# A change to a kernel

A Trainium2 kernel in raw Bass. Each change is traced through the code before it is run; then its result is given, and at the end why.

## The inputs

From the reference program:

~~~python
D_MODEL = 1024
BATCH = 1
SEQ = 1024
DEPTH = 2
D_CONV = 512
CONV_WIDTH = 31
N_HEADS = 8
D_HEAD_OUT = 64
D_ATTN = N_HEADS * D_HEAD_OUT
D_MIX = D_CONV + D_ATTN
Q_LORA = 256
KV_LORA = 128
N_IDX_HEADS = 8
D_IDX = 64
TOPK_MAX = 256
N_BUCKETS = 32
MAX_DISTANCE = 128
Q_BLOCK = 128
EPS = 1e-6
SPLIT_SIZES = (D_CONV, D_CONV, D_CONV, Q_LORA, KV_LORA, D_IDX, N_IDX_HEADS, D_ATTN)
D_IN_PROJ = sum(SPLIT_SIZES)
DEPTH_2 = 1
D_RG = D_MODEL
RG_BLOCK_W = 256
RG_BLOCKS = D_RG // RG_BLOCK_W
CONV_W = 4
RG_C = 8.0
HG_EXPAND = 128
HG_HEADS = D_MODEL // HG_EXPAND
HG_DK = HG_EXPAND
HG_DV = D_MODEL // HG_HEADS
HG_CHUNK = 32
F_MIN = 1e-30
D_FF = 4 * D_MODEL
NORM_EPS = 1e-6
SPLIT_SIZES_2 = (D_RG, D_RG, HG_HEADS * HG_DK, HG_HEADS * HG_DK, HG_HEADS * HG_DV, HG_HEADS * HG_DV, D_MODEL, D_MODEL)
D_IN = sum(SPLIT_SIZES_2)
SPLIT_POINTS = tuple(np.cumsum(SPLIT_SIZES_2)[:-1].tolist())
_drawn_inputs = setup_inputs
def setup_inputs(seed=0):
    out = dict(first_inputs(seed))
    for name, value in second_inputs(seed + 1).items():
        if name != "x":
            out[name + "_2"] = value
    return out
def setup_inputs(seed=0):
    import zlib
    import numpy as np
    out = dict(_drawn_inputs(seed))
    spreads = {}
    factors = {'conv_b': 2.841,
     'conv_ln_b': 3.891,
     'q_norm_g': 3.692,
     'norm_mix_2': 3.859,
     'b_r_2': 55.567,
     'b_i_2': 28.669,
     'hg_norm_2': 23.253,
     'norm_mlp_2': 12.406,
     'norm_final_2': 7.409,
     'conv_b_2': 5.228}
    for name, (base, spread) in spreads.items():
        noise = np.random.default_rng([zlib.crc32(name.encode()), seed]).standard_normal(out[name].shape)
        drawn = base * np.exp(spread * noise) if base else spread * noise
        out[name] = __import__('jax').numpy.asarray(drawn.astype(out[name].dtype))
    for name, factor in factors.items():
        out[name] = (out[name] * factor).astype(out[name].dtype)
    return out
~~~

## The kernel

This version passes the check below. Parts that the changes do not touch are left out, as marked.

~~~python
from contextlib import ExitStack
import concourse.bass as bass
import concourse.mybir as mybir
import numpy as np
F32, BF16, I32 = mybir.dt.float32, mybir.dt.bfloat16, mybir.dt.int32
ALU, ACT, AX = mybir.AluOpType, mybir.ActivationFunctionType, mybir.AxisListType
P = 128
DC = 512
T = 1024
NT = T // P
D = 1024
KT = D // P
# ... lines 13 to 28 left out
CHUNKS = [(l, c) for l in range(LAYERS) for c in L_CHUNKS]
# ... lines 30 to 33 left out
CHUNK_AT = {c: n for n, c in enumerate(CHUNKS)}
# ... lines 35 to 46 left out
    big = 16 + (np.log(nf / np.float32(16)) / np.float32(np.log(8.0)) * np.float32(16)).astype(np.int32)
# ... lines 48 to 63 left out
def build(nc, ap, events):
    ctx = ExitStack()
    with ctx:
# ... lines 67 to 76 left out
        s_conv_act = ctx.enter_context(nc.semaphore("conv_act"))
        s_conv_dve = ctx.enter_context(nc.semaphore("conv_dve"))
# ... lines 79 to 83 left out
        s_gemm = ctx.enter_context(nc.semaphore("gemm"))
# ... lines 85 to 127 left out
        s_w_split = ctx.enter_context(nc.semaphore("w_split"))
# ... lines 129 to 135 left out
        s_xnew = ctx.enter_context(nc.semaphore("xnew"))
        s_yr = ctx.enter_context(nc.semaphore("yr"))
        s_y_half = ctx.enter_context(nc.semaphore("y_half"))
        s_y_tok = ctx.enter_context(nc.semaphore("y_tok"))
        s_ya = ctx.enter_context(nc.semaphore("ya"))
        s_ya_hi = ctx.enter_context(nc.semaphore("ya_hi"))
        s_ya_lo = ctx.enter_context(nc.semaphore("ya_lo"))
# ... lines 143 to 146 left out
        def mark(sem, *what, by=1):
            counts[sem.name] = counts.get(sem.name, 0) + by
            assert (sem.name, *what) not in seen, (sem.name, what)
            seen[(sem.name, *what)] = counts[sem.name]
            return by
        def also(sem, *what):
            seen[(sem.name, *what)] = counts[sem.name]
        def when(sem, *what):
            return events[(sem.name, *what)] if events else 1
# ... lines 156 to 183 left out
        big = [psum("big0", [P, 1024]), psum("big1", [P, 1024])]
# ... lines 185 to 192 left out
        slot = {}
        def take(pe, pool, *what):
            n = turns.get(pool, 0) % len(pools[pool])
            turns[pool] = turns.get(pool, 0) + 1
            out, ids = pools[pool][n]
            if events:
                for before in dict.fromkeys(last_use[i] for i in ids if i in last_use):
                    for sem, value in events[("read", *before)]:
                        pe.wait_ge(sems[sem], value)
            for i in ids:
                last_use[i] = what
            slot[what] = n
            return out
# ... lines 206 to 209 left out
        def mm3(pe, out, a, b, start, stop):
            (ah, al), (bh, bl) = a, b
            pe.matmul(out, ah, bh, start=start, stop=False)
            pe.matmul(out, ah, bl, start=False, stop=False)
            return pe.matmul(out, al, bh, start=False, stop=stop)
        def chunk(l, name, kt):
            n = CHUNK_AT[(l, name)] % RING
            return [w[:, n, :].rearrange("p (k c) -> p k c", k=kt) for w in (w_hi, w_lo)]
        def v_(name, i, n=1):
            return vec[:, VEC[name] + i:VEC[name] + i + n]
        hT = (ht_hi, ht_lo)
# ... lines 221 to 226 left out
        ACTED = fl(4096, 4096).rearrange("p (c t) -> p c t", c=4)
# ... lines 228 to 237 left out
        LN_T = [bf(at, 4096).rearrange("p (c t) -> p c t", c=4), bf(at + 2048, 4096).rearrange("p (c t) -> p c t", c=4)]
# ... lines 239 to 241 left out
        SC = fl(at, 4224)
# ... lines 243 to 272 left out
        GB = [fl(at - 256 - 1024 - 1024 - 2048 - 4224 - 4096 + 1024 * i, 1024) for i in range(4)]
# ... lines 274 to 279 left out
        XB = [SC[:, 1024 * i:1024 * (i + 1)] for i in range(4)] + [GB[i] for i in range(4)]
# ... lines 281 to 284 left out
        S_SSQ, S_RSTD, S_SSQ2, S_RSTD2, S_GS, S_W, S_NMX = 0, 8, 16, 24, 32, 96, 160
# ... lines 286 to 328 left out
        def _(sp):
# ... lines 330 to 366 left out
            for n in range(RING, len(CHUNKS)):
# ... lines 368 to 386 left out
                for l in range(LAYERS):
                    if n == (l + 1) * len(L_CHUNKS) + 2:
# ... lines 389 to 393 left out
                        for i in range(NT):
                            sp.wait_ge(s_xnew, when(s_xnew, l, i))
                            sp.dma_start(AP_["xs"][l][i * P:(i + 1) * P, :], XB[i]).then_inc(s_x_out[i], mark(s_x_out[i], l, by=16))
# ... lines 397 to 410 left out
        def _(pool):
# ... lines 412 to 414 left out
            for n in range(len(CHUNKS)):
# ... lines 416 to 430 left out
                ins.then_inc(s_w_split, mark(s_w_split, n))
        @block.tensor
        def _(pe):
            def gemm_f(l, name, ct, key, rhs=hT, kts=KT, cols=None, pool="big", cw=256, N=T, between=None):
                w = chunk(l, name, CH // cw)
                g = take(pe, pool, *key)
                c0 = ct * P if cols is None else cols[0]
                m = P if cols is None else cols[1] - cols[0]
                for half in range(N // 512):
                    for k in range(kts):
                        ins = mm3(pe, g[0:m, half * 512:(half + 1) * 512], [x[:, k, c0:c0 + m] for x in w],
                                  [x[:, k, half * 512:(half + 1) * 512] for x in rhs], k == 0, k == kts - 1)
                    if half == 0 and between:
                        between()
                ins.then_inc(s_gemm, mark(s_gemm, *key))
            def chunk_used(l, name, sem):
                seen[("used", CHUNK_AT[(l, name)])] = (sem.name, counts[sem.name])
# ... lines 448 to 474 left out
            def transpose_x(l):
                for half in range(2):
                    for j in range(4):
                        pe.wait_ge(s_xn, when(s_xn, l, half * 4 + j))
                    for kp in range(4):
                        g = take(pe, "big", "hx", l, half, kp)
# ... lines 481 to 486 left out
                        ada_pieces(l, 1)
            def gates(l, c):
                pe.wait_ge(s_w_split, when(s_w_split, CHUNK_AT[(l, f"g{c}")]))
                gemm_f(l, f"g{c}", 0, ("g", l, 2 * c))
                gemm_f(l, f"g{c}", 1, ("g", l, 2 * c + 1))
                chunk_used(l, f"g{c}", s_gemm)
            def gates_by_token(l, c):
                pe.wait_ge(s_w_split, when(s_w_split, CHUNK_AT[(l, f"g{c + 2}")]))
                w = chunk(l, f"g{c + 2}", KT)
                for tp in range(4):
                    g = take(pe, "big", "gt", l, c, tp)
                    for j in range(2):
                        t0 = (2 * tp + j) * P
                        for k in range(KT):
                            ins = mm3(pe, g[:, j * 512:j * 512 + 256], [x[:, k, t0:t0 + P] for x in hT],
                                      [x[:, k, :] for x in w], k == 0, k == KT - 1)
                    ins.then_inc(s_gemm, mark(s_gemm, "gt", l, c, tp))
                chunk_used(l, f"g{c + 2}", s_gemm)
            def conv_in(l, name, half, ada):
                pe.wait_ge(s_w_split, when(s_w_split, CHUNK_AT[(l, f"{name}{half}")]))
                w = chunk(l, f"{name}{half}", KT)
                for jh in range(2):
                    g = take(pe, "big", name, l, half, jh)
                    for jj in range(4):
                        for k in range(KT):
                            ins = mm3(pe, g[:, jj * 256:(jj + 1) * 256], [phase(x[:, k, :], 4 * jh + jj) for x in hT], [x[:, k, :] for x in w], k == 0, k == KT - 1)
                    ins.then_inc(s_gemm, mark(s_gemm, name, l, half, jh))
                    if jh == 1:
                        chunk_used(l, f"{name}{half}", s_gemm)
                    ada_pieces(l, ada)
            def conv_turn(l, half):
                for jh in range(2):
                    pe.wait_ge(s_conv_dve, when(s_conv_dve, "glu", l, half, jh))
# ... lines 520 to 524 left out
            def conv(l, k):
                pe.wait_ge(s_w_split, when(s_w_split, CHUNK_AT[(l, f"cv{k}")]))
                pe.wait_ge(s_conv_dve, when(s_conv_dve, "pad", l))
                pe.wait_ge(s_conv_dve, when(s_conv_dve, "x_lo", l, conv_groups(k)[-1] // 4))
                w = [x[:, 0:3 * LAGS * P].rearrange("p (g d c) -> p g d c", g=3, d=LAGS) for x in (w_hi[:, CHUNK_AT[(l, f"cv{k}")] % RING, :], w_lo[:, CHUNK_AT[(l, f"cv{k}")] % RING, :])]
                g = take(pe, "c", "cv", l, k)
                for i, grp in enumerate(conv_groups(k)):
                    for d in range(LAGS):
                        ins = mm3(pe, g[:, i * P:(i + 1) * P], [x[:, grp, LAGS - 1 - d:LAGS - 1 - d + P] for x in XG], [x[:, i, d, :] for x in w], d == 0, d == LAGS - 1)
                ins.then_inc(s_gemm, mark(s_gemm, "cv", l, k))
                chunk_used(l, f"cv{k}", s_gemm)
            def normed_turn(l):
                pe.wait_ge(s_conv_act, when(s_conv_act, "ln_z", l, PH - 1))
                for ct in range(4):
                    for ih in range(2):
                        g = take(pe, "c", "zt", l, ct, ih)
# ... lines 541 to 558 stand in the diff
                for half in range(2):
                    for j, s in enumerate(srcs):
                        ins = pe.matmul(g[:, half * 512:(half + 1) * 512], ones, s[:, half * 512:(half + 1) * 512],
                                        start=j == 0, stop=j == len(srcs) - 1)
                ins.then_inc(s_gemm, mark(s_gemm, *key))
            def out_proj(l, yT):
                for c in range(4):
                    pe.wait_ge(s_w_split, when(s_w_split, CHUNK_AT[(l, f"o{c}")]))
                    w = chunk(l, f"o{c}", KT)
                    for tp in range(4):
                        g = take(pe, "big", "y", l, c, tp)
                        for j in range(2):
                            t0 = (2 * tp + j) * P
                            for k in range(KT):
                                ins = mm3(pe, g[:, j * 512:j * 512 + 256], [x[:, k, t0:t0 + P] for x in yT],
# ... lines 574 to 585 left out
            for l in range(LAYERS):
                transpose_x(l)
                pe.wait_ge(s_ht_lo, when(s_ht_lo, "all", l))
                pe.wait_ge(s_w_split, when(s_w_split, CHUNK_AT[(l, "cq")]))
# ... lines 590 to 592 left out
                pe.wait_ge(s_w_split, when(s_w_split, CHUNK_AT[(l, "kvk")]))
# ... lines 594 to 600 left out
                pe.wait_ge(s_w_split, when(s_w_split, CHUNK_AT[(l, "qi")]))
# ... lines 602 to 625 left out
                for tb in range(2, NT):
                    N = (tb + 1) * P
# ... lines 628 to 651 left out
                conv(l, 6)
                conv(l, 7)
                gates_by_token(l, 0)
                conv(l, 8)
                conv(l, 9)
                conv(l, 10)
                gates_by_token(l, 1)
                normed_turn(l)
                pe.wait_ge(s_w_split, when(s_w_split, CHUNK_AT[(l, "pw2")]))
                pe.wait_ge(s_conv_dve, when(s_conv_dve, "ln_lo", l, 3))
                for n in range(4):
                    gemm_f(l, "pw2", n, ("pw2", l, n), rhs=LN_T, kts=4, cw=512)
                chunk_used(l, "pw2", s_gemm)
                pe.wait_ge(s_conv_dve, when(s_conv_dve, "yc_lo", l, 3))
                out_half(l, "c", [x[:, 0:4, :] for x in hT])
                pe.wait_ge(s_w_split, when(s_w_split, CHUNK_AT[(l, "uq")]))
                pe.wait_ge(s_w_split, when(s_w_split, CHUNK_AT[(l, "uv")]))
                uq, uv = chunk(l, "uq", 2), chunk(l, "uv", 1)
                pe.wait_ge(s_latent_dve, when(s_latent_dve, "kvtok_lo", l))
                steps = [(tb, h) for tb in range(NT) for h in range(NH)]
                def queries(tb):
                    g = take(pe, "big", "qt", l, tb)
                    for h in range(NH):
                        for k in range(2):
                            ins = mm3(pe, g[:, h * P:(h + 1) * P], [x[:, k, h * P:(h + 1) * P] for x in uq],
                                      [x[:, k, tb * P:(tb + 1) * P] for x in CQ], k == 0, k == 1)
                    ins.then_inc(s_gemm, mark(s_gemm, "qt", l, tb))
                def logits(tb, h):
                    N = (tb + 1) * P
                    pe.wait_ge(s_qt_lo, when(s_qt_lo, l, tb))
                    g = take(pe, "big", "lg", l, tb, h)
# ... lines 683 to 718 left out
                for i in range(n + 8):
# ... lines 720 to 725 left out
                    if 3 <= i < n + 5:
                        g = take(pe, "o", "o", l, i)
                    if 3 <= i < n + 3:
                        weigh(*steps[i - 3], g)
                    if 5 <= i < n + 5:
                        values(*steps[i - 5], g)
                    if 1 <= i <= n:
# ... lines 733 to 740 stand in the diff
                for c in ("xa", "f", "q"):
                    pe.wait_ge(s_w_split, when(s_w_split, CHUNK_AT[(2, f"{c}{b}")]))
                    gemm_f(2, f"{c}{b}", 0, (c, b, 0))
                    gemm_f(2, f"{c}{b}", 1, (c, b, 1))
                    chunk_used(2, f"{c}{b}", s_gemm)
                pe.wait_ge(s_w_split, when(s_w_split, CHUNK_AT[(2, f"v{b}")]))
                w = chunk(2, f"v{b}", KT)
                for tp in range(4):
                    g = take(pe, "big", "v", b, tp)
                    for j in range(2):
                        t0 = (2 * tp + j) * P
                        for k in range(KT):
                            ins = mm3(pe, g[:, j * 512:j * 512 + 256], [x[:, k, t0:t0 + P] for x in hT],
# ... lines 754 to 756 left out
                def hgrn(c, st):
                    key = (b, c, st)
                    v = VT[:, :, c * P:(c + 1) * P]
                    if st == "diag":
                        pe.wait_ge(s_read_act, when(s_read_act, "q", b, c))
                        pe.wait_ge(s_hgrn_dve, when(s_hgrn_dve, "kf0", b, c))
                        for half in range(2):
                            g = take(pe, "t", "hs", *key, half)
                            for s in range(4):
                                t0 = (half * 4 + s) * P
                                ins = pe.matmul(g[:, s * P:(s + 1) * P], KF[c][:, t0:t0 + P], QE[c][:, t0:t0 + P], start=True, stop=True)
                            ins.then_inc(s_hgrn, mark(s_hgrn, *key, half))
                    elif st == "tr":
                        pe.wait_ge(s_hgrn_dve, when(s_hgrn_dve, "lvl", b, c, 6))
                        for half in range(2):
                            g = take(pe, "t", "hs", *key, half)
                            for s in range(4):
                                t0 = (half * 4 + s) * P
# ... lines 775 to 813 left out
                for u, (c, n) in enumerate(units):
                    if c in "ri":
                        if u == 0:
                            pe.wait_ge(s_w_split, when(s_w_split, CHUNK_AT[(2, f"ri{b}")]))
# ... lines 818 to 822 left out
                    else:
                        pe.wait_ge(s_w_split, when(s_w_split, CHUNK_AT[(2, f"{c}{b}")]))
# ... lines 825 to 850 left out
        def _(act):
            def tok_norm(l, i, src, col_ssq, col_rstd, name):
                act.activation(HFW, src, ACT.Square, accum_out=s_(col_ssq + i)).then_inc(s_sq, mark(s_sq, name, l, i))
                act.wait_ge(s_sq, when(s_sq, name, l, i))
                act.activation(s_(col_rstd + i), s_(col_ssq + i), ACT.Sqrt, scale=1.0 / D, bias=s_(S_EPS)).then_inc(s_rms, mark(s_rms, name, l, i))
# ... lines 856 to 873 left out
            for l in range(LAYERS):
# ... lines 875 to 881 left out
                    act.activation(HF[k % 4], tile("big", "hx", l, half, kp)[:, 512:1024], ACT.Identity, scale=GSL[l][:, 8 + k:9 + k], bias=GSL[l][:, k:k + 1]).then_inc(s_hf_act, mark(s_hf_act, l, half, k))
# ... lines 883 to 897 left out
                    g = tile("big", "cq", l, k)
# ... lines 899 to 904 left out
                act.activation(KVSQ, tile("big", "kv", l)[:, :], ACT.Square).then_inc(s_latent_act, mark(s_latent_act, "kv_sq", l))
                act.activation(RAW, tile("big", "kv", l)[:, :], ACT.Copy).then_inc(s_latent_act, mark(s_latent_act, "kv_raw", l))
                freed(s_latent_act, "kv", l)
                act.wait_ge(s_gemm, when(s_gemm, "cqs", l))
                act.activation(SQ[:, T:2 * T], tile("big", "cqs", l)[:, :], ACT.Sqrt, scale=1.0 / 256, bias=s_(S_EPS)).then_inc(s_latent_act, mark(s_latent_act, "cq_rms", l))
                freed(s_latent_act, "cqs", l)
                act.wait_ge(s_gemm, when(s_gemm, "ki", l))
                act.activation(RB, tile("big", "ki", l)[:, :], ACT.Copy).then_inc(s_latent_act, mark(s_latent_act, "ki_raw", l))
                act.activation(KID[0], tile("big", "ki", l)[:, :], ACT.Copy).then_inc(s_latent_act, mark(s_latent_act, "ki_hi", l))
# ... lines 914 to 918 left out
                act.activation(RMS, tile("big", "kvs", l)[:, :], ACT.Sqrt, scale=1.0 / 128, bias=s_(S_EPS)).then_inc(s_latent_act, mark(s_latent_act, "kv_rms", l))
# ... lines 920 to 923 left out
                                   tile("big", "wg", l, half, jh)[:, :].rearrange("p (j g c) -> p j g c", j=4, g=16), ACT.Sigmoid).then_inc(s_read_act, mark(s_read_act, "wg", l, half, jh))
                    freed(s_read_act, "wg", l, half, jh)
                def conv_high(k):
# ... lines 927 to 931 left out
                    for q in range(PIECES):
                        c0, c1 = q * CH // PIECES, (q + 1) * CH // PIECES
                        act.activation(w_hi[:, n % RING, c0:c1], stage[:, n % RING, c0:c1], ACT.Copy).then_inc(s_cv_hi, mark(s_cv_hi, n, q))
                def conv_x(q):
# ... lines 936 to 938 left out
                    act.activation(XG[0][:, 4 * q:4 * q + 4, LAGS - 1:XW], tile("c", "xt", l, q)[:, :].rearrange("p (g m) -> p g m", g=4), ACT.Copy).then_inc(s_conv_act, mark(s_conv_act, "x_hi", l, q))
                def gate(ct):
                    act.wait_ge(s_gemm, when(s_gemm, "g", l, ct))
                    act.wait_ge(s_gemm, when(s_gemm, "xt", l, 4 * (ct // 2) + 3))
                    act.activation(GC[ct], tile("big", "g", l, ct)[:, :], ACT.Silu).then_inc(s_read_act, mark(s_read_act, "g", l, ct))
                    freed(s_read_act, "g", l, ct)
                def gate_by_token(c, tp):
                    n = c * 4 + tp
                    buf = HFW[:, n % 2 * 512:n % 2 * 512 + 512].rearrange("p (j c) -> p j c", j=2)
                    act.wait_ge(s_gemm, when(s_gemm, "gt", l, c, tp))
                    if n >= 2:
                        act.wait_ge(s_gt_out[n % 2], when(s_gt_out[n % 2], l, n - 2))
                    elif l == 0:
                        act.wait_ge(s_dve_setup, when(s_dve_setup, "gate_row", 1))
                    act.activation(buf, tile("big", "gt", l, c, tp)[:, :].rearrange("p (j c) -> p j c", j=2)[:, :, 0:256], ACT.Silu).then_inc(s_read_act, mark(s_read_act, "gt", l, c, tp))
                    freed(s_read_act, "gt", l, c, tp)
                    act.wait_ge(s_read_act, when(s_read_act, "gt", l, c, tp))
                    act.dma_start(AP_["gt"][2 * tp:2 * tp + 2, :, c * 256:(c + 1) * 256].rearrange("j p c -> p j c"), buf).then_inc(s_gt_out[n % 2], mark(s_gt_out[n % 2], l, n, by=16))
                for n in range(4):
                    act.wait_ge(s_gemm, when(s_gemm, "qi", l, n))
                    act.activation(QI[2 * n][0:64, :], tile("big", "qi", l, n)[0:64, :], ACT.Copy).then_inc(s_latent_act, mark(s_latent_act, "qi_hi", l, 2 * n))
                    act.activation(QI[2 * n + 1][64:128, :], tile("big", "qi", l, n)[64:128, :], ACT.Copy).then_inc(s_latent_act, mark(s_latent_act, "qi_hi", l, 2 * n + 1))
                act.wait_ge(s_latent_dve, when(s_latent_dve, "kv_n", l))
                act.activation(KVT[0], RAW, ACT.Copy).then_inc(s_latent_act, mark(s_latent_act, "kvt_hi", l))
                act.wait_ge(s_gemm, when(s_gemm, "kvtok", l))
                act.activation(KVK[0], tile("big", "kvtok", l)[:, :].rearrange("p (s c) -> p s c", s=NT), ACT.Copy).then_inc(s_latent_act, mark(s_latent_act, "kvtok_hi", l))
                act.wait_ge(s_latent_dve, when(s_latent_dve, "cq_lo", l, 1))
                steps = [(tb, h) for tb in TBS for h in range(NH)]
                for i, (tb, h) in enumerate(steps):
                    N = (tb + 1) * P
# ... lines 969 to 971 left out
                    act.activation(PB[i % 2][:, 0:N], tile("big", "s", l, tb, h)[:, 0:N], ACT.Relu).then_inc(s_relu, mark(s_relu, l, i))
# ... lines 973 to 1006 left out
                for tp in range(4):
                    gate_by_token(0, tp)
                conv_high(10)
                gate_by_token(1, 0)
                act.wait_ge(s_stats, when(s_stats, "var", l))
                act.activation(LRSTD, MV[:, :, 1], ACT.Sqrt, bias=s_(S_EPS)).then_inc(s_conv_act, mark(s_conv_act, "ln_rms", l))
                gate_by_token(1, 1)
                act.wait_ge(s_stats, when(s_stats, "shift", l))
                for i in range(PH):
                    act.activation(YC[:, i, :], YC[:, i, :], ACT.Identity, scale=LRSTD[:, i:i + 1], bias=LSHIFT[:, i:i + 1]).then_inc(s_conv_act, mark(s_conv_act, "ln_z", l, i))
                gate_by_token(1, 2)
                gate_by_token(1, 3)
                act.wait_ge(s_gemm, when(s_gemm, "cv", l, 10))
                for ct in range(4):
                    for ih in range(2):
                        act.wait_ge(s_gemm, when(s_gemm, "zt", l, ct, ih))
# ... lines 1023 to 1032 stand in the diff
                act.wait_ge(s_gt_out[0], when(s_gt_out[0], l, 6))
                act.wait_ge(s_gt_out[1], when(s_gt_out[1], l, 7))
                for c in range(2):
                    for tp in range(4):
                        act.wait_ge(s_gemm, when(s_gemm, "yc", l, c, tp))
                        act.activation(X_TOK[:, 2 * tp:2 * tp + 2, c * 512:(c + 1) * 512], tile("big", "yc", l, c, tp)[:, :].rearrange("p (j c) -> p j c", j=2),
                                       ACT.Copy).then_inc(s_y_half, mark(s_y_half, l, c, tp))
                        freed(s_y_half, "yc", l, c, tp)
                steps = [(tb, h) for tb in range(NT) for h in range(NH)]
                n = len(steps)
                act.wait_ge(s_conv_dve, when(s_conv_dve, "yc_lo", l, 3))
# ... lines 1044 to 1047 left out
                    act.activation(QT[tb % 2][0], tile("big", "qt", l, tb)[:, :].rearrange("p (h t) -> p h t", h=NH), ACT.Copy,
                                   scale=-float(P) ** (-0.5)).then_inc(s_qt_hi, mark(s_qt_hi, l, tb))
                queries(0)
                for i in range(n + 8):
                    if 8 <= i and steps[i - 8][1] == NH - 1:
                        tb = steps[i - 8][0]
                        act.wait_ge(s_gemm, when(s_gemm, "yt", l, tb))
                        act.activation(ht_hi[:, 4:8, tb * P:(tb + 1) * P], tile("big", "yt", l, tb)[:, 0:512].rearrange("p (c t) -> p c t", c=4), ACT.Copy).then_inc(s_ya_hi, mark(s_ya_hi, l, tb))
# ... lines 1056 to 1060 left out
                    if 2 <= i < n + 2:
                        tb, h = steps[i - 2]
                        for q0 in range(0, tb + 1, 4):
# ... lines 1064 to 1067 left out
                            act.activation(PT[h % 2][0][:, q0 * P:(q0 + m) * P], tile("t", "pt", l, tb, h, q0)[:, 0:m * P], ACT.Copy).then_inc(s_pt_hi, mark(s_pt_hi, l, tb, h, q0))
                    if 6 <= i < n + 6:
# ... lines 1070 to 1073 left out
                        act.activation(YR[tb % 2][:, h * 64:h * 64 + 64], tile("o", "o", l, i - 1)[:, P:P + 64], ACT.Copy).then_inc(s_yr, mark(s_yr, l, tb, h))
                        freed(s_yr, "o", l, i - 1)
                    if 4 <= i < n + 4:
# ... lines 1077 to 1080 left out
                        act.activation(OT[h % 2][0], tile("o", "o", l, i - 1)[:, 0:P], ACT.Copy).then_inc(s_ot_hi, mark(s_ot_hi, l, tb, h))
                    if i < n:
                        tb, h = steps[i]
                        N = (tb + 1) * P
                        act.wait_ge(s_lmax, when(s_lmax, l, tb, h))
                        if h == 0 and tb >= 2:
                            act.wait_ge(s_ya, when(s_ya, l, tb - 2))
# ... lines 1088 to 1100 stand in the diff
                for i, (half, kp) in enumerate(pairs):
                    k = 2 * kp + 1
                    act.wait_ge(s_gemm, when(s_gemm, "hx", l, half, kp))
                    if i >= 2:
                        act.wait_ge(s_ht_lo, when(s_ht_lo, l, pairs[i - 2][0], 2 * pairs[i - 2][1] + 1))
                    act.activation(HF[k % 4], tile("big", "hx", l, half, kp)[:, 512:1024], ACT.Identity, scale=GSL[l][:, 8 + k:9 + k], bias=GSL[l][:, k:k + 1]).then_inc(s_hf_act, mark(s_hf_act, l, half, k))
                    freed(s_hf_act, "hx", l, half, kp)
                    act.wait_ge(s_hf, when(s_hf, l, half, k - 1))
                    act.activation(ht_hi[:, k - 1, half * 512:(half + 1) * 512], HF[(k - 1) % 4], ACT.Copy).then_inc(s_ht_hi, mark(s_ht_hi, l, half, k - 1))
                    act.wait_ge(s_hf_act, when(s_hf_act, l, half, k))
                    act.activation(ht_hi[:, k, half * 512:(half + 1) * 512], HF[k % 4], ACT.Copy).then_inc(s_ht_hi, mark(s_ht_hi, l, half, k))
# ... lines 1112 to 1118 left out
            for b in range(4):
# ... lines 1120 to 1128 left out
                    g = tile("big", "f", b, c)
# ... lines 1130 to 1132 left out
                for c in range(2):
                    act.wait_ge(s_rg_dve, when(s_rg_dve, "xc", b, c))
                    act.activation(XS[0][:, c, :], XC[c], ACT.Copy).then_inc(s_rg_act, mark(s_rg_act, "xs_hi", b, c))
# ... lines 1136 to 1140 left out
                for tp in range(4):
                    act.wait_ge(s_gemm, when(s_gemm, "v", b, tp))
                    act.activation(VT[:, 2 * tp:2 * tp + 2, :], tile("big", "v", b, tp)[:, :].rearrange("p (j c) -> p j c", j=2)[:, :, 0:256], ACT.Copy).then_inc(s_hgrn_act, mark(s_hgrn_act, "v_in", b, tp))
                    freed(s_hgrn_act, "v", b, tp)
                def hgrn(c, st):
                    key = (b, c, st)
                    if st == "tr":
                        for half in range(2):
# ... lines 1149 to 1151 left out
                            act.activation(KT_[:, half * 512:(half + 1) * 512], tile("t", "hs", *key, half)[:, :], ACT.Copy).then_inc(s_hgrn_act, mark(s_hgrn_act, "kt", b, c, half))
                            freed(s_hgrn_act, "hs", *key, half)
                    elif st == "o":
                        for half in range(2):
# ... lines 1156 to 1160 left out
                            act.activation(OO[:, half * 512:(half + 1) * 512], g[:, :], ACT.Copy).then_inc(s_hgrn_act, mark(s_hgrn_act, "o_in", b, c, half))
# ... lines 1162 to 1234 left out
        def _(dve):
# ... lines 1236 to 1273 left out
                        g = tile("big", "hx", l, half, kp)
# ... lines 1275 to 1319 left out
            for l in range(LAYERS):
# ... lines 1321 to 1350 left out
                    dve.tensor_tensor(QI[2 * n][64:128, :], tile("big", "qi", l, n)[0:64, :], QI[2 * n][0:64, :], ALU.subtract)
                    dve.wait_ge(s_latent_act, when(s_latent_act, "qi_hi", l, 2 * n + 1))
                    dve.tensor_tensor(QI[2 * n + 1][0:64, :], tile("big", "qi", l, n)[64:128, :], QI[2 * n + 1][64:128, :], ALU.subtract).then_inc(s_latent_dve, mark(s_latent_dve, "qi_lo", l, n))
# ... lines 1354 to 1357 left out
                dve.tensor_tensor(KVK[1], tile("big", "kvtok", l)[:, :].rearrange("p (s c) -> p s c", s=NT), KVK[0], ALU.subtract).then_inc(s_latent_dve, mark(s_latent_dve, "kvtok_lo", l))
# ... lines 1359 to 1362 left out
                for i, (tb, h) in enumerate(steps):
                    N = (tb + 1) * P
# ... lines 1365 to 1388 left out
                def glu(half, jh):
# ... lines 1390 to 1392 left out
                    dve.tensor_tensor(x, tile("big", "wv", l, half, jh)[:, :].rearrange("p (j g c) -> p j g c", j=4, g=16), x, ALU.mult).then_inc(s_conv_dve, mark(s_conv_dve, "glu", l, half, jh))
                    freed(s_conv_dve, "wv", l, half, jh)
                def conv_pad():
# ... lines 1396 to 1399 left out
                    dve.memset(XG[1][:, :, 0:LAGS - 1], 0.0).then_inc(s_conv_dve, mark(s_conv_dve, "pad", l))
                def conv_x(q):
                    dve.wait_ge(s_conv_act, when(s_conv_act, "x_hi", l, q))
                    dve.tensor_tensor(XG[1][:, 4 * q:4 * q + 4, LAGS - 1:XW], tile("c", "xt", l, q)[:, :].rearrange("p (g m) -> p g m", g=4),
                                      XG[0][:, 4 * q:4 * q + 4, LAGS - 1:XW], ALU.subtract).then_inc(s_conv_dve, mark(s_conv_dve, "x_lo", l, q))
                    freed(s_conv_dve, "xt", l, q)
                def conv_out(k):
                    n = len(conv_groups(k))
                    c0, c1 = 3 * k * CG, 3 * k * CG + n * CG
                    dve.wait_ge(s_gemm, when(s_gemm, "cv", l, k))
                    dve.wait_ge(s_cb_in, when(s_cb_in, l))
                    dve.tensor_tensor(YC[:, :, c0:c1].rearrange("p i (g c) -> p g i c", g=n), tile("c", "cv", l, k)[:, 0:n * P].rearrange("p (g i c) -> p g i c", g=n, i=PH),
                                      CBROW[:, c0:c1].rearrange("p (g c) -> p g c", g=n).unsqueeze(2).broadcast_to((P, n, PH, CG)), ALU.add).then_inc(s_conv_dve, mark(s_conv_dve, "cv", l, k))
                    freed(s_conv_dve, "cv", l, k)
                def conv_stats():
                    dve.wait_ge(s_conv_dve, when(s_conv_dve, "cv", l, 10))
                    for i in range(PH):
                        ins = dve.bn_stats(STATS[:, i, :], YC[:, i, :])
                    step(ins)
                    for i in range(PH):
                        ins = dve.bn_aggr(MV[:, i, :], STATS[:, i, :])
                    ins.then_inc(s_stats, mark(s_stats, "var", l))
                def conv_shift():
                    dve.wait_ge(s_conv_act, when(s_conv_act, "ln_rms", l))
                    step(dve.reciprocal(LRSTD, LRSTD))
                    dve.wait_ge(s_stats, when(s_stats, "var", l))
                    dve.scalar_tensor_tensor(LSHIFT, MV[:, :, 0], -1.0, LRSTD, ALU.mult, ALU.mult).then_inc(s_stats, mark(s_stats, "shift", l))
                def split_normed(c):
                    dve.wait_ge(s_conv_act, when(s_conv_act, "ln_hi", l, c))
                    dve.tensor_tensor(LN_T[1][:, c, :], ACTED[:, c, :], LN_T[0][:, c, :], ALU.subtract).then_inc(s_conv_dve, mark(s_conv_dve, "ln_lo", l, c))
                def gated_convolution(n):
                    dve.wait_ge(s_gemm, when(s_gemm, "pw2", l, n))
                    dve.wait_ge(s_read_act, when(s_read_act, "g", l, n))
                    dve.tensor_tensor(GC[n], tile("big", "pw2", l, n)[:, :], GC[n], ALU.mult).then_inc(s_conv_dve, mark(s_conv_dve, "yc", l, n))
                    freed(s_conv_dve, "pw2", l, n)
                    dve.wait_ge(s_conv_act, when(s_conv_act, "yc_hi", l, n))
                    dve.tensor_tensor(ht_lo[:, n, :], GC[n], ht_hi[:, n, :], ALU.subtract).then_inc(s_conv_dve, mark(s_conv_dve, "yc_lo", l, n))
# ... lines 1437 to 1441 left out
                def beside(slot):
# ... lines 1443 to 1456 left out
                    if slot == 14:
                        conv_out(0)
                    if slot == 15:
                        conv_out(1)
                    if slot == 16:
                        glu(1, 0)
                    if slot == 18:
                        glu(1, 1)
                    if slot == 19:
                        conv_out(2)
                    if slot == 20:
                        conv_out(3)
                    if slot == 23:
                        for q in range(4, 8):
                            conv_x(q)
# ... lines 1472 to 1480 stand in the diff
                    found = smalli[:, 48:56]
                    step(dve.tensor_scalar(found[:, 0:a1 - a0], cnt[:, a0:a1], TOPK - 0.5, None, ALU.is_ge))
                    step(dve.tensor_scalar(up, fa, 31, None, ALU.arith_shift_right))
# ... lines 1484 to 1525 left out
                for j, tb in enumerate(TBS):
                    N = (tb + 1) * P
                    beside(32 + j)
                    thr = f_end[:, j:j + 1].bitcast(F32)
                    eq, run = PB[0][:, 0:N], PB[1][:, 0:N]
                    step(dve.tensor_scalar(eq, score[tb], thr, None, ALU.is_equal))
                    step(dve.tensor_tensor_scan(run, eq, eq, 0.0, ALU.add, ALU.max))
# ... lines 1533 to 1543 stand in the diff
                    gated_convolution(n)
                steps = [(tb, h) for tb in range(NT) for h in range(NH)]
                n = len(steps)
                def queries(tb):
                    dve.wait_ge(s_qt_hi, when(s_qt_hi, l, tb))
                    dve.scalar_tensor_tensor(QT[tb % 2][1], tile("big", "qt", l, tb)[:, :].rearrange("p (h t) -> p h t", h=NH), -float(P) ** (-0.5),
                                             QT[tb % 2][0], ALU.mult, ALU.subtract).then_inc(s_qt_lo, mark(s_qt_lo, l, tb))
# ... lines 1551 to 1557 left out
                for i in range(n + 8):
                    if 8 <= i and steps[i - 8][1] == NH - 1:
                        tb = steps[i - 8][0]
                        dve.wait_ge(s_ya_hi, when(s_ya_hi, l, tb))
                        dve.tensor_tensor(ht_lo[:, 4:8, tb * P:(tb + 1) * P], tile("big", "yt", l, tb)[:, 0:512].rearrange("p (c t) -> p c t", c=4), ht_hi[:, 4:8, tb * P:(tb + 1) * P], ALU.subtract).then_inc(s_ya_lo, mark(s_ya_lo, l, tb))
# ... lines 1563 to 1565 left out
                    if i < n:
                        tb, h = steps[i]
                        N = (tb + 1) * P
# ... lines 1569 to 1571 left out
                        dve.tensor_tensor_reduce(PB[h % 2][:, 0:N], tile("big", "lg", l, tb, h)[:, 0:N], mask_of(tb), 1.0, -NEG, ALU.add, ALU.min,
                                                 s_(S_NMX + h % 2)).then_inc(s_lmax, mark(s_lmax, l, tb, h))
# ... lines 1574 to 1595 left out
                def residual(i):
                    rstd("y", l, i, S_RSTD)
                    step(dve.scalar_tensor_tensor(X_TOK[:, i, :], X_TOK[:, i, :], s_(S_RSTD + i), gate_row[:, l, :], ALU.mult, ALU.mult))
                    dve.wait_ge(s_x_old[i], when(s_x_old[i], l))
                    dve.tensor_tensor(XB[i], XB[i], X_TOK[:, i, :], ALU.add).then_inc(s_xnew, mark(s_xnew, l, i))
# ... lines 1601 to 1617 stand in the diff
            dve.wait_ge(s_dve_setup, when(s_dve_setup, "lb"))
            dve.wait_ge(s_dve_setup, when(s_dve_setup, "gain", 2))
            dve.wait_ge(s_dve_setup, when(s_dve_setup, "gain", 3))
# ... lines 1621 to 1625 left out
            for b in range(4):
# ... lines 1627 to 1651 left out
                def hgrn(c, st):
# ... lines 1653 to 1676 left out
                    elif isinstance(st, int):
# ... lines 1678 to 1683 left out
                        pair = tot.rearrange("p (j two) -> p j two", two=2)
# ... lines 1685 to 1687 left out
                        dve.tensor_tensor(TOT(st + 1), pair[:, :, 0], pair[:, :, 1], ALU.mult).then_inc(s_hgrn_dve, mark(s_hgrn_dve, "tot", b, c, st))
                        dve.tensor_tensor(q[:, :, 1, :], q[:, :, 1, :], pair[:, :, 0].unsqueeze(2).broadcast_to((P, nj, h)), ALU.mult).then_inc(s_hgrn_dve, mark(s_hgrn_dve, "qe", b, c, st))
                        dve.tensor_tensor(k[:, :, 0, :], k[:, :, 0, :], pair[:, :, 1].unsqueeze(2).broadcast_to((P, nj, h)), ALU.mult).then_inc(s_hgrn_dve, mark(s_hgrn_dve, "lvl", b, c, st))
# ... lines 1691 to 1750 left out
                    dve.tensor_tensor(x, x, tile("big", "y", 2, c, tp)[:, :].rearrange("p (j c) -> p j c", j=2)[:, :, 0:256], ALU.add).then_inc(s_x_y, mark(s_x_y, c, tp))
# ... lines 1752 to 1810 left out
        for ct in range(4):
            put(l, f"g{ct}", wi[:, 1024 + ct * 256:1024 + (ct + 1) * 256] if ct < 2 else wi[:, 1992 + (ct - 2) * 256:1992 + (ct - 1) * 256])
        for half in range(2):
# ... lines 1814 to 1875 left out
~~~

## The check

Each version is built for the chip and then run in the instruction-level simulator with its race detector on. The run must end, and the outputs must be finite and agree with the reference within bounds. A version can fail by a data race, a semaphore race, a deadlock, NaN or inf, wrong values, a read of memory that it has not written, or a refusal by the build. The simulator fills memory that was never written with NaN and refuses most reads of bytes that still belong to an earlier tile. The race detector takes semaphore waits and drains, with what follows from them, as order. Queue order serves between TensorE's matmuls and transposes, except in the row-tile case below; on another engine it does not order a compute instruction's write after an earlier compute instruction's read, whatever the distance. It also counts as data races, when nothing orders them, two engines on one PSUM bank and 32-partition quadrant, reads included; two matmuls from different row tiles of one tiling mode into one bank and quadrant; and two Pool instructions in which different Q7 cores both read or both write the same 16 partitions, the cores being counted from each operand's start partition. A wait on an engine's compute instruction covers its earlier compute instructions. Most reads of SBUF or PSUM bytes last written under another tensor's name are refused, padding included.

## Change 1, to the kernel above

~~~diff
--- before.py
+++ after.py
@@ -541,18 +541,20 @@
                         for i in range(4):
                             ins = pe.transpose(g[:, i * P:(i + 1) * P], YC[:, 4 * ih + i, ct * P:(ct + 1) * P], ident)
                         ins.then_inc(s_gemm, mark(s_gemm, "zt", l, ct, ih))
+            def out_tile(l, part, yT, c, tp):
+                w = chunk(l, f"o{part}{c}", 4)
+                g = take(pe, "big", "y" + part, l, c, tp)
+                for j in range(2):
+                    t0 = (2 * tp + j) * P
+                    for k in range(4):
+                        ins = mm3(pe, g[:, j * 512:(j + 1) * 512], [x[:, k, t0:t0 + P] for x in yT],
+                                  [x[:, k, :] for x in w], k == 0, k == 3)
+                ins.then_inc(s_gemm, mark(s_gemm, "y" + part, l, c, tp))
             def out_half(l, part, yT):
                 for c in range(2):
                     pe.wait_ge(s_w_split, when(s_w_split, CHUNK_AT[(l, f"o{part}{c}")]))
-                    w = chunk(l, f"o{part}{c}", 4)
                     for tp in range(4):
-                        g = take(pe, "big", "y" + part, l, c, tp)
-                        for j in range(2):
-                            t0 = (2 * tp + j) * P
-                            for k in range(4):
-                                ins = mm3(pe, g[:, j * 512:(j + 1) * 512], [x[:, k, t0:t0 + P] for x in yT],
-                                          [x[:, k, :] for x in w], k == 0, k == 3)
-                        ins.then_inc(s_gemm, mark(s_gemm, "y" + part, l, c, tp))
+                        out_tile(l, part, yT, c, tp)
                     chunk_used(l, f"o{part}{c}", s_gemm)
             def ones_sum(key, srcs):
                 g = take(pe, "big", *key)
@@ -733,8 +735,14 @@
                         turn(*steps[i - 1])
                 chunk_used(l, "uq", s_gemm)
                 chunk_used(l, "uv", s_weigh)
-                pe.wait_ge(s_ya_lo, when(s_ya_lo, l, NT - 1))
-                out_half(l, "a", [x[:, 4:8, :] for x in hT])
+                for c in range(2):
+                    pe.wait_ge(s_w_split, when(s_w_split, CHUNK_AT[(l, f"oa{c}")]))
+                for tp in range(4):
+                    pe.wait_ge(s_ya_lo, when(s_ya_lo, l, 2 * tp + 1))
+                    for c in range(2):
+                        out_tile(l, "a", [x[:, 4:8, :] for x in hT], c, tp)
+                        if tp == 3:
+                            chunk_used(l, f"oa{c}", s_gemm)
             transpose_x(2)
             pe.wait_ge(s_ht_lo, when(s_ht_lo, "all", 2))
             for b in range(4):
@@ -1023,10 +1031,10 @@
                         act.activation(ACTED[:, ct, :].rearrange("p (m i) -> p i m", i=PH)[:, 4 * ih:4 * ih + 4, :], tile("c", "zt", l, ct, ih)[:, :].rearrange("p (i m) -> p i m", i=4), ACT.Silu,
                                        scale=v_("ln_g", l * 4 + ct), bias=v_("ln_b", l * 4 + ct)).then_inc(s_conv_act, mark(s_conv_act, "ln_y", l, ct, ih))
                         freed(s_conv_act, "zt", l, ct, ih)
-                act.wait_ge(s_gemm, when(s_gemm, "zt", l, 3, 1))
-                for c in range(4):
-                    act.wait_ge(s_conv_act, when(s_conv_act, "ln_y", l, c, 1))
-                    act.activation(LN_T[0][:, c, :], ACTED[:, c, :], ACT.Copy).then_inc(s_conv_act, mark(s_conv_act, "ln_hi", l, c))
+                    if ct == 0:
+                        act.wait_ge(s_gemm, when(s_gemm, "zt", l, 3, 1))
+                    act.wait_ge(s_conv_act, when(s_conv_act, "ln_y", l, ct, 1))
+                    act.activation(LN_T[0][:, ct, :], ACTED[:, ct, :], ACT.Copy).then_inc(s_conv_act, mark(s_conv_act, "ln_hi", l, ct))
                 for n in range(4):
                     act.wait_ge(s_conv_dve, when(s_conv_dve, "yc", l, n))
                     act.activation(ht_hi[:, n, :], GC[n], ACT.Copy).then_inc(s_conv_act, mark(s_conv_act, "yc_hi", l, n))
@@ -1088,13 +1096,13 @@
                         act.activation(PB[h % 2][:, 0:N], PB[h % 2][:, 0:N], ACT.Exp, scale=-1.0, bias=s_(S_NMX + h % 2), accum_out=s_(S_SUM8 + tb % 2 * 8 + h)).then_inc(s_prob, mark(s_prob, l, tb, h))
                         if h == 3 and tb < NT - 1:
                             queries(tb + 1)
-                for i in range(NT + 1):
-                    if i < NT:
-                        act.wait_ge(s_y_tok, when(s_y_tok, l, 1, i // 2))
+                for tp in range(4):
+                    act.wait_ge(s_y_tok, when(s_y_tok, l, 1, tp))
+                    for i in (2 * tp, 2 * tp + 1):
                         tok_norm(l, i, X_TOK[:, i, :], S_SSQ, S_RSTD, "y")
-                    if i:
-                        act.wait_ge(s_xnew, when(s_xnew, l, i - 1))
-                        tok_norm(l + 1, i - 1, XB[i - 1], S_SSQ2, S_RSTD2, "x")
+                    for i in (2 * tp, 2 * tp + 1):
+                        act.wait_ge(s_xnew, when(s_xnew, l, i))
+                        tok_norm(l + 1, i, XB[i], S_SSQ2, S_RSTD2, "x")
             def ht_part(l):
                 act.wait_ge(s_dve_setup, when(s_dve_setup, "gain", l))
                 pairs = [(half, kp) for half in range(2) for kp in range(4)]
@@ -1472,9 +1480,16 @@
                     if slot == 25:
                         conv_out(4)
                         conv_out(5)
-                    if slot == 33:
+                    if slot == 31:
                         conv_out(6)
                         conv_out(7)
+                    if slot == 34:
+                        conv_out(8)
+                        conv_out(9)
+                        conv_out(10)
+                        conv_stats()
+                    if slot == 35:
+                        conv_shift()
                 def next_up():
                     up, lo, hi = [smalli[:, 24 + 8 * i:24 + 8 * i + a1 - a0] for i in range(3)]
                     fa = f_end[:, a0:a1]
@@ -1533,11 +1548,6 @@
                     step(dve.scalar_tensor_tensor(eq, run, s_(S_KEEP + j), eq, ALU.is_le, ALU.mult))
                     step(dve.scalar_tensor_tensor(eq, score[tb], thr, eq, ALU.is_gt, ALU.add))
                     step(dve.tensor_scalar(score[tb], eq, -1.0, NEG, ALU.add, ALU.mult))
-                conv_out(8)
-                conv_out(9)
-                conv_out(10)
-                conv_stats()
-                conv_shift()
                 for n in range(4):
                     split_normed(n)
                 for n in range(4):
@@ -1601,17 +1611,16 @@
                     if i:
                         dve.wait_ge(s_xnew, when(s_xnew, l, i - 1))
                         normalise(l + 1, i - 1, XB[i - 1])
-                for c in range(2):
-                    for tp in range(4):
+                for tp in range(4):
+                    for c in range(2):
                         dve.wait_ge(s_gemm, when(s_gemm, "ya", l, c, tp))
                         dve.wait_ge(s_y_half, when(s_y_half, l, c, tp))
                         y = X_TOK[:, 2 * tp:2 * tp + 2, c * 512:(c + 1) * 512]
                         dve.tensor_tensor(y, y, tile("big", "ya", l, c, tp)[:, :].rearrange("p (j c) -> p j c", j=2), ALU.add).then_inc(s_y_tok, mark(s_y_tok, l, c, tp))
                         freed(s_y_tok, "ya", l, c, tp)
-                        if c == 1 and tp:
-                            residual(2 * tp - 2)
+                        if c == 0 and tp:
                             residual(2 * tp - 1)
-                residual(6)
+                    residual(2 * tp)
                 residual(7)
                 dve.wait_ge(s_xnew, when(s_xnew, l, NT - 1))
                 normalise(l + 1, NT - 1, XB[NT - 1])
~~~

### Trace

1. The diff, hunk by hunk.
 - PE `out_tile`: the body of `out_half` moved out; pool "big", ring chunks `o{part}{c}`.
 - PE "a" half: loops now tp outer, c inner; `s_ya_lo` waited per tp; both chunk waits come first; `chunk_used` at tp 3.
 - ACT `LN_T[0]` copies: moved into the ct loop, with the wait on "zt" (3,1) at ct 0. Pool "c", `s_conv_act`.
 - ACT token norms: pairs of y, then pairs of x.
 - DVE `beside`: conv_out 6 and 7 at slot 31; 8 to 10 and stats at 34; shift at 35.
 - DVE after the selection: those five calls removed.
 - DVE "ya" adds: tp outer, c inner; residuals interleaved.

2. `out_tile` on the "c" half. `w = chunk(...)` is now evaluated per tile with the same c, so the bytes are the same. The take order stays (0,0), (0,1) … (1,3). Shapes are unchanged: `g[:, j*512:(j+1)*512]` is one 2 KiB bank for j=0 and the next for j=1, k 0..3 with start at k=0 and stop at k=3. Equivalent.

3. PE "a" half. Does each tile read only finished tokens? At tp=0, t0 is 0 and 128, and the wait is `s_ya_lo` at tb 1. DVE writes ht_lo for tb 0 and then tb 1, incrementing `s_ya_lo` each time, and each write follows `dve.wait_ge(s_ya_hi, ...)`, so ACT's ht_hi columns are covered too. At tp=1 the wait is tb 3, tokens 256..511. At tp=3 it is tb 7, tokens 768..1023. Every read is covered.

4. Weights of the "a" half. oa0 and oa1 must now be resident together. They were both waited on before any tile. "uq" and "uv" are likewise live together, so the ring holds at least two. `chunk_used` for oa0 records the count just after tile (c=0, tp=3), its last reader, and oa1 the count after (1,3). Pool splits oa1 behind an older chunk's use, which does not depend on oa0's release when the ring holds two or more. No cycle there.

5. Pool "big" for "ya". PE takes (0,0), (1,0), (0,1), (1,1) … with c first. DVE adds in the order tp 0: c 0, c 1; tp 1: c 0, c 1. The two orders agree, so each reused slot waits for an add that DVE reaches.

6. DVE and ACT at the tail: can they wait on each other? Trip tp=0: DVE adds c 0 and c 1; `s_y_tok` (1,0) fires; ACT does y0 and y1, then waits for xnew 0. DVE runs residual(0), which needs y0, and gives xnew 0. ACT does x0, then waits for xnew 1. Trip tp=1: DVE adds c 0, runs residual(1), which needs y1, gives xnew 1, and normalises 0 from x0. It adds c 1, and residual(2) needs y2; ACT has passed x1 and `s_y_tok` (1,1), so y2 comes. Trip tp=3: add c 0, residual(5), add c 1, residual(6) from `residual(2 * tp)`, then residual(7) outside. Indices 0 to 7 occur once each. ACT's last x7 waits for xnew 7, which DVE gives before its final normalise. No cycle, and no duplicate `mark` key.

7. Scratch of `tok_norm`. Each Square writes `HFW` and is followed by `act.wait_ge(s_sq, ...)` on itself, so the next Square is ordered after it. The wait on `s_y_tok` (1,tp) also covers c 0 of the same tp, being an earlier DVE instruction. Token 2tp-1 is updated between the adds of tokens 2tp and 2tp+1, on disjoint rows of `X_TOK`. Closed.

8. DVE slots 31, 34 and 35. `beside(32 + j)` runs inside the selection loop, and `conv_out(10)` there waits on "cv" 10. PE issues conv 8, 9, 10 after `gates_by_token(l, 0)`, whose tiles ACT frees in `gate_by_token`. ACT's `conv_high(10)` follows those. `conv_stats` precedes ACT's "ln_rms", and `conv_shift` waits for it in slot 35. Nothing printed in that chain waits for the end of selection. The consequence is that ACT may write `ACTED` and `LN_T` while DVE is still in slots 36 and 37 on `PB` and `score`. Whether those share bytes is in lines left out, so this stays open.

9. ACT's "zt" loop, old form. PE's `normed_turn` takes eight "c" tiles: (0,0)=0, (0,1)=1, (1,0)=2, (1,1)=3, (2,0)=4, (2,1)=5, (3,0)=6, (3,1)=7. ACT consumed all eight with `freed(s_conv_act, "zt", ...)` and only then waited for "zt" (3,1), which had necessarily been issued.

10. New form. At ct=0 ACT reads tiles 0 and 1 and frees them, then executes `if ct == 0: act.wait_ge(s_gemm, when(s_gemm, "zt", l, 3, 1))`. Can PE reach tile 7 with only tiles 0 and 1 freed? `take` makes PE wait on `events[("read", *before)]` for the slot's previous holder. With N slots, tile 7 reuses tile 7-N, and tile 6 reuses 6-N. Only 0 and 1 are free, so N must be at least 6.

11. How many slots can "c" have? The declaration of the pools is left out. Each "zt" tile fills 4·128 = 512 fp32, one 2 KiB bank. The Trainium skill's PSUM page gives 8 banks per partition. `big0` and `big1`, [P, 1024] each, take 2 + 2 = 4 banks. That leaves 4 for everything outside them, and "c" tiles live beside "big" tiles (gates). Six slots would need "c" to share banks with "big". The likely size is at most 4.

12. Run with N=4. PE issues tiles 0..3 at once. Tiles 4 and 5 wait for ACT's reads of 0 and 1, which happen. Tile 6 = (3,0) waits for ACT's read of tile 2 = (1,0), a `s_conv_act` value produced at ct=1. ACT stands at ct=0 waiting for tile 7's increment of `s_gemm`. PE stands at tile 6. Neither moves. With N smaller, PE stops earlier, with the same result.

13. Could another engine release it? Tile 2's `freed` names `s_conv_act`, incremented by ACT alone in the shown lines, and "ln_y" (1,0) is behind the wait in ACT's own stream. `s_gemm` for (3,1) comes only from PE's transposes. DVE then waits in `split_normed(0)` for "ln_hi" 0, also behind ACT's wait. The cycle closes in layer 0.

14. Weighing. Token norms, residuals, ring use and "ya" order all hold. Step 8 leaves a possible overlap in unseen aliasing. The ACT/PE cycle over pool "c" occurs on every schedule unless that pool has six or more slots, which the bank count argues against. The forecast is a run that stops in layer 0, ACT at the moved wait and PE in `take`.

Verdict before the run: it deadlocks (chance of passing: 10 in 100).

### Result

The version deadlocked.

~~~text
DeadlockException: Deadlock detected!
simulate(): machine quiescent with 41 timeline(s) still parked — deadlock:
  core 0 I-222: parked on SemWait { wait: SyncWait { sync_type: semaphore, id: 167, ant_name: Some("w_split"), wait_mode: sem_ge_imm, wait_value: Some(26), wait_reg: None }, receive_overhead_ns: 0 }
  core 0 I-24509: parked on SemWait { wait: SyncWait { sync_type: semaphore, id: 118, ant_name: Some("gemm"), wait_mode: sem_ge_imm, wait_value: Some(114), wait_reg: None }, receive_overhead_ns: 4 }
  core 0 I-28825: parked on SemWait { wait: SyncWait { sync_type: semaphore, id: 111, ant_name: Some("conv_act"), wait_mode: sem_ge_imm, wait_value: Some(20), wait_reg: None }, receive_overhead_ns: 7 }
  core 0 I-5338: parked on SemWait { wait: SyncWait { sync_type: semaphore, id: 111, ant_name: Some("conv_act"), wait_mode: sem_ge_imm, wait_value: Some(21), wait_reg: None }, receive_overhead_ns: 29 }
[cut]
~~~

## Trying a fix

Steps 10 to 13 found it. In the cut message, `gemm` 114 is likely ACT's early "zt" (3,1) wait, `conv_act` 21 PE's wait for "ln_y" (1,0), and 20 DVE's for "ln_hi" 0. The wait must follow enough frees; after ct 2, two slots suffice.

~~~diff
--- before.py
+++ after.py
@@ -1032,8 +1032,9 @@
                                        scale=v_("ln_g", l * 4 + ct), bias=v_("ln_b", l * 4 + ct)).then_inc(s_conv_act, mark(s_conv_act, "ln_y", l, ct, ih))
                         freed(s_conv_act, "zt", l, ct, ih)
-                    if ct == 0:
+                    if ct == 2:
                         act.wait_ge(s_gemm, when(s_gemm, "zt", l, 3, 1))
-                    act.wait_ge(s_conv_act, when(s_conv_act, "ln_y", l, ct, 1))
-                    act.activation(LN_T[0][:, ct, :], ACTED[:, ct, :], ACT.Copy).then_inc(s_conv_act, mark(s_conv_act, "ln_hi", l, ct))
+                    for c in {2: (0, 1, 2), 3: (3,)}.get(ct, ()):
+                        act.wait_ge(s_conv_act, when(s_conv_act, "ln_y", l, c, 1))
+                        act.activation(LN_T[0][:, c, :], ACTED[:, c, :], ACT.Copy).then_inc(s_conv_act, mark(s_conv_act, "ln_hi", l, c))
                 for n in range(4):
                     act.wait_ge(s_conv_dve, when(s_conv_dve, "yc", l, n))
~~~

At ct 2, tiles 0 to 5 are freed, so PE can issue tiles 6 and 7 if "c" has at least two slots. Every `LN_T[0]` copy still follows the last transpose, which protects `YC` if they share bytes. Copies 0 to 2 stay ahead of the last ct's reads. A single slot would still deadlock. The earlier `conv_shift` may also let ACT overwrite bytes that DVE's selection uses; the hidden layout leaves that possible, though less likely than a pass. Chance of passing: 80 in 100.

The patched version passed the check.

The pass confirms that the moved wait closes the cycle and that the change's other hunks hold in the simulator; the patched version was not run on a chip. It cures the fault without order added for the check's sake. It gives up the copies of ct 0 and 1 inside their own trips: both now come at ct 2. The pool size was a guess at left-out lines; the pass bears out at least two slots.

## Why change 1 failed

The rule comes from `take` in the code: PE writes a slot's next tile only after the reads of its previous holder. A consumer may wait for a producer's last tile only once it has freed enough tiles for the producer to get there. Before the change, ACT's loop freed all eight "zt" tiles ahead of the wait, so any pool size worked. The rule rests on the code's semaphores, so a chip would hang too (not run).

The trace in hindsight. The forecast of a deadlock was right; step 12 decided it, from the pool size guessed in step 11. Step 13 holds too.

The pool lines are left out. The deadlock shows fewer than six slots and the patched version's pass at least two; nothing printed settles the size between.

Step 8 left open whether ACT's earlier writes share bytes with `PB` or `score`. The first run stopped before ACT wrote any of `LN_T` and before the tail of steps 5 to 7. The patched version ran through both with no race reported, which fits steps 5 to 7 and removes step 8's doubt as far as the check goes.

To carry over. When a wait for a producer's last tile is moved into the consumer's loop, count how many tiles the consumer has freed at that point and whether the producer can reach the last one with the pool's slots.
